# A change to a kernel

A Trainium2 kernel in Tile. Each change is traced through the code before it is run; then its result is given, and at the end why.

## The inputs

From the reference program:

~~~python
D_MODEL = 1024
BATCH = 1
SEQ = 1024
DEPTH = 1
DEC_BATCH = 1
DEC_SEQ = 32
PAST_LEN = 128
CHUNK = 64
N_PAST_CHUNKS = 8
ATT_HEADS = 8
ATT_HEAD_DIM = 64
ATT_WIDTH = ATT_HEADS * ATT_HEAD_DIM
MAX_REL = 256
REL_SIZE = MAX_REL + CHUNK
M_HEADS = 4
M_HEAD_DIM = 128
M_WIDTH = M_HEADS * M_HEAD_DIM
CONV_W = 4
D_FF = -(-8 * D_MODEL // (3 * 256)) * 256
IN_WIDTH = 3 * ATT_WIDTH + 4 * M_WIDTH + 2 * M_HEADS + 2 * D_MODEL
EPS = 1e-6
NEG = -1e30
kernel_name = 'hybrid_stream_bandattn_mlstm_step'
_drawn_inputs = setup_inputs
def setup_inputs(seed: int = 0) -> dict:
    key = jax.random.key(seed)
    ks = jax.random.split(key, 32)
    f32 = jnp.float32
    D = D_MODEL
    def nrm(k, shape, scale):
        return jax.random.normal(k, shape, f32) * scale
    pc = min(N_PAST_CHUNKS * CHUNK, PAST_LEN)
    b_if = jnp.concatenate([
        nrm(ks[14], (DEPTH, M_HEADS), 0.1),
        jnp.linspace(3.0, 6.0, M_HEADS, dtype=f32)[None, :] + nrm(ks[15], (DEPTH, M_HEADS), 0.1),
    ], axis=-1)
    return {
        'x_prompt': nrm(ks[0], (BATCH, SEQ, D), 1.0),
        'x_sample': nrm(ks[1], (DEC_BATCH, DEC_SEQ, D), 1.0),
        'cache_k': nrm(ks[2], (DEPTH, DEC_BATCH, pc, ATT_HEADS, ATT_HEAD_DIM), 1.0),
        'cache_v': nrm(ks[3], (DEPTH, DEC_BATCH, pc, ATT_HEADS, ATT_HEAD_DIM), 1.0),
        'state_conv': nrm(ks[4], (DEPTH, DEC_BATCH, CONV_W - 1, 2 * M_WIDTH), 1.0),
        'state_C': nrm(ks[5], (DEPTH, DEC_BATCH, M_HEADS, M_HEAD_DIM, M_HEAD_DIM), 1.0),
        'state_n': nrm(ks[6], (DEPTH, DEC_BATCH, M_HEADS, M_HEAD_DIM), 1.0),
        'state_m': nrm(ks[7], (DEPTH, DEC_BATCH, M_HEADS), 1.0),
        'c_prompt': nrm(ks[8], (BATCH, D), 1.0),
        'c_sample': nrm(ks[9], (DEC_BATCH, D), 1.0),
        'w_ada': nrm(ks[10], (DEPTH, D, 6 * D), 0.5 * D ** -0.5),
        'b_ada': nrm(ks[11], (DEPTH, 6 * D), 0.02),
        'g_mix': 1.0 + nrm(ks[12], (DEPTH, D), 0.02),
        'w_in': nrm(ks[13], (DEPTH, D, IN_WIDTH), D ** -0.5),
        'b_if': b_if,
        'conv_w': nrm(ks[16], (DEPTH, CONV_W, 2 * M_WIDTH), CONV_W ** -0.5),
        'conv_b': nrm(ks[17], (DEPTH, 2 * M_WIDTH), 0.02),
        'rel_bias': nrm(ks[18], (DEPTH, ATT_HEADS, REL_SIZE), 0.5),
        'mh_gain': 1.0 + nrm(ks[19], (DEPTH, M_WIDTH), 0.02),
        'w_br_att': nrm(ks[20], (DEPTH, ATT_WIDTH, D), ATT_WIDTH ** -0.5),
        'w_br_mlstm': nrm(ks[21], (DEPTH, M_WIDTH, D), M_WIDTH ** -0.5),
        'w_out': nrm(ks[22], (DEPTH, D, D), D ** -0.5),
        'g_ffn': 1.0 + nrm(ks[23], (DEPTH, D), 0.02),
        'w_gate_up': nrm(ks[24], (DEPTH, D, 2 * D_FF), D ** -0.5),
        'w_down': nrm(ks[25], (DEPTH, D_FF, D), D_FF ** -0.5),
        'g_final': 1.0 + nrm(ks[26], (D,), 0.02),
    }
def setup_inputs(seed=0):
    import zlib
    import numpy as np
    out = dict(_drawn_inputs(seed))
    spreads = {}
    factors = {'cache_k': 3.1, 'rel_bias': 4.908, 'mh_gain': 28.668, 'g_ffn': 8.0, 'g_final': 7.47}
    for name, (base, spread) in spreads.items():
        noise = np.random.default_rng([zlib.crc32(name.encode()), seed]).standard_normal(out[name].shape)
        drawn = base * np.exp(spread * noise) if base else spread * noise
        out[name] = jnp.asarray(drawn.astype(out[name].dtype))
    for name, factor in factors.items():
        out[name] = (out[name] * factor).astype(out[name].dtype)
    return out
~~~

## The kernel

This version passes the check below. Parts that the changes do not touch are left out, as marked.

~~~python
from contextlib import ExitStack
import concourse.bass as bass
import concourse.tile as tile
from concourse import mybir
from concourse.masks import make_identity
from concourse._compat import with_exitstack
F32 = mybir.dt.float32
F32R = mybir.dt.float32r
BF16 = mybir.dt.bfloat16
AF = mybir.ActivationFunctionType
ALU = mybir.AluOpType
ENG = mybir.EngineType
PSUM = bass.MemoryType.PSUM
DRAM = bass.MemoryType.DRAM
P = 128
# ... lines 16 to 21 left out
KD = D // P
H = 8
DH = 64
# ... lines 25 to 33 left out
QA, KA, VA, QM, KM, VM, OM, GT, GA, GM = 0, 512, 1024, 1536, 2048, 2560, 3072, 3584, 3592, 4616
R_ADA, R_GMIX, R_GFFN, R_GAIN, R_CW, R_CB, R_C = 0, 48, 56, 64, 68, 100, 108
PASSES = ((0, 0), (1, 0), (0, 1))
ROWS = ((slice(0, DH), slice(DH, P)), (slice(DH, P), slice(0, DH)))
def col_segments(lo, hi):
    out = []
    if lo < S:
        out.append((0, lo, min(hi, S)))
    if hi > S:
        out.append((1, max(lo, S), hi))
    return out
class Weights:
    def __init__(self):
        self.blocks = []
        self.loaded = self.split_n = self.done = 0
        self.ahead = 2
        self.hold = None
    def add(self, block):
        self.blocks.append(block)
    def advance(self):
# ... lines 54 to 57 left out
        while True:
            room = self.split_n < min(n, self.done + self.ahead) and self.split_n < self.loaded - (self.loaded < n)
            if room and blocks[self.split_n] is self.hold:
# ... lines 61 to 65 left out
            elif self.loaded < min(n, self.split_n + 3):
                x = blocks[self.loaded]
                x[3] = x[0]()
                self.loaded += 1
            else:
                return
    def load(self, n):
        while self.loaded < n:
            x = self.blocks[self.loaded]
            x[3] = x[0]()
            self.loaded += 1
    def use(self, w):
        self.advance()
        assert any(w is x for x in self.blocks[self.done:self.split_n])
# ... lines 80 to 82 left out
class Side:
# ... lines 84 to 86 left out
    def start(self, gen, steps, ticks, delay=0):
        job = [gen, steps / ticks, -delay * steps / ticks]
        self.jobs.append(job)
# ... lines 90 to 111 left out
def hybrid_stream_step(
# ... lines 113 to 115 left out
    c_prompt, c_sample, w_ada, b_ada, g_mix, w_in, b_if, conv_w, conv_b, rel_row,
# ... lines 117 to 120 left out
):
    nc = tc.nc
    dbg = dbg or {}
    pe, act, dve, pool, sp = nc.tensor, nc.scalar, nc.vector, nc.gpsimd, nc.sync
    xp, xs_in = x_prompt[0], x_sample[0]
    w_in, w_ada, w_out, w_down = w_in[0], w_ada[0], w_out[0], w_down[0]
    w_bra, w_brm, w_gu = w_br_att[0], w_br_mlstm[0], w_gate_up[0]
    cp = ctx.enter_context(tc.tile_pool(name="const", bufs=1))
    slots = ctx.enter_context(tc.tile_pool(name="slots", bufs=16))
    wraw = ctx.enter_context(tc.tile_pool(name="wraw", bufs=3))
# ... lines 131 to 140 left out
    def nm(s):
        uid[0] += 1
        return f"{s}_{uid[0]}"
    def slot(shape, dt=F32):
        return slots.tile(shape, dt, tag="s", name=nm("s"))
    def tmpt(shape=(P, T), dt=F32):
        return tmp.tile(list(shape), dt, tag="t", name=nm("t"))
    def mmt():
        return mm.tile([P, 512], F32, tag="mm", name=nm("mm"))
    def ps_s():
        return ps.tile([P, 1024], F32, tag="S", name=nm("psS"))
    def ps_t():
        return ps.tile([P, 1024], F32, tag="PT", name=nm("psT"))
    def ps_v():
        return ps.tile([P, 512], F32, tag="pv", name=nm("psV"))
    def f(ap):
        return ap.bitcast(F32)
    side = Side()
    W = Weights()
    ident = cp.tile([P, P], F32, name="ident")
    make_identity(nc, ident)
    ones = cp.tile([P, 2], F32, name="ones")
    pool.memset(ones, 1.0)
    rows2 = cp.tile([P, 2], F32, name="rows2")
    pool.memset(rows2, 0.0)
    pool.memset(rows2[:DH, 0:1], 1.0)
    pool.memset(rows2[DH:, 1:2], 1.0)
# ... lines 168 to 174 left out
            act.dma_start(prow[row:row + src.shape[-1] // P], src.rearrange("o (r c) -> (o r) c", c=P))
        act.dma_start(prow[R_CW:R_CW + 32], conv_w.rearrange("o j (r c) -> (o j r) c", c=P))
    for i in range(KD):
        if i % 2 == 0:
            xt = slot([P, 2, D])
            xtok += [xt[:, 0], xt[:, 1]]
        sp.dma_start(xtok[i], xp[i * P:(i + 1) * P])
        if i == 3:
            param_loads()
    xsm = tmpt((TS, D))
    sp.dma_start(xsm, xs_in)
    NR = R_C + 16
    cols = cp.tile([P, NR], F32, name="cols")
    csil = cp.tile([P, KD, 2], F32, name="csil")
    cmix = cp.tile([P, 2, KD], F32, name="cmix")
    def param_cols():
        pt = ps_v()
        pe.transpose(pt[:, :NR], prow[:NR], ident[:NR, :NR])
        dve.tensor_copy(cols, pt[:, :NR])
        act.activation(csil, cols[:, R_C:R_C + 16].rearrange("p (c k) -> p k c", c=2), AF.Silu)
        for c in range(2):
            pool.tensor_copy(cmix[:DH, c], csil[:DH, :, c])
            pool.tensor_copy(cmix[DH:, c], csil[DH:, :, 1 - c])
    def bc2(ap):
        return ap.unsqueeze(1).to_broadcast([P, 2, KD])
    def bcast_cols(dst, col, widths, base):
        at, i = base, 0
        while i < len(widths):
            pt = mmt()
            o, start = 0, at
            while i < len(widths) and o + widths[i] <= 512:
                n = widths[i]
                pe.matmul(pt[:, o:o + n], col[:n, i:i + 1].to_broadcast([n, P]), ident[:n, :n],
                          start=True, stop=True)
                o += n
                i += 1
            act.activation(dst[:, start:start + o], pt[:, :o], AF.Copy)
            at += o
    ssq = cp.tile([P, NB], F32, name="ssq")
    pool.memset(ssq, 1.0)
    rstd = cp.tile([P, NB], F32, name="rstd")
    xres = dr.tile([KD, P, T], F32, name="xres")
    xTs, xns = [], []
    for j in range(KD):
        if j % 2 == 0:
# ... lines 220 to 231 stand in the diff
        junk = tmpt((P, D), BF16)
        dve.tensor_tensor_reduce(junk[:n], src, src, 1.0, 0.0, ALU.mult, ALU.add, ssq[:n, i:i + 1])
    def x_transposes(g, j):
        pt = mmt()
        for i in range(4):
            pe.transpose(pt[:, i * P:(i + 1) * P], xtok[g * 4 + i][:, j * P:(j + 1) * P], ident)
        act.activation(xTs[j][:, g * 512:(g + 1) * 512], pt, AF.Copy)
    for g in range(2):
        for i in range(4):
            square_sum(g * 4 + i)
        for j in range(KD):
            if g == 1 and j == 2:
                param_cols()
            x_transposes(g, j)
    square_sum(8)
    for j0 in range(0, KD, 4):
        pt = mmt()
        for j in range(j0, j0 + 4):
            pe.transpose(pt[:, (j - j0) * TS:(j - j0 + 1) * TS], xsm[:, j * P:(j + 1) * P], ident[:TS, :TS])
        for j in range(j0, j0 + 4):
            act.activation(xTs[j][:, S:T], pt[:, (j - j0) * TS:(j - j0 + 1) * TS], AF.Copy)
# ... lines 253 to 268 stand in the diff
                if k == 0:
                    dve.tensor_scalar(acv[c], was[k][:, :NV * P], csil[:, k, c:c + 1], None, op0=ALU.mult)
                else:
                    dve.scalar_tensor_tensor(acv[c], was[k][:, :NV * P], csil[:, k, c:c + 1], acv[c],
# ... lines 273 to 288 stand in the diff
        if i:
            dve.scalar_tensor_tensor(s1, s1, 1.0, bc2(cols[:, R_GMIX:R_GMIX + 8]), op0=ALU.add, op1=ALU.mult)
    hs = []
    def scaled_x(j, lo=0, hi=T):
        if j % 2 == 0 and lo == 0:
# ... lines 294 to 310 stand in the diff
            scaled_x(j + 1) if j + 1 < KD else None
            low_h(j)
            return
# ... lines 314 to 322 stand in the diff
    def wsplit_tile():
        return wsp.tile([P, 2, 4, P], F32R, tag="wsp", name=nm("wsp"))
    def split_to(dst, src, eng=dve):
        act.activation(dst[:, 0], src, AF.Copy)
        eng.tensor_tensor(dst[:, 1], src, f(dst[:, 0]), op=ALU.subtract)
    def weight(parts, nk, uses=3, home=None):
        def load():
            raw = wraw.tile([P, KD, P], F32, tag="wraw", name=nm("wraw"))
            k = 0
            for src in parts:
                n = src.shape[0] // P
                sp.dma_start(raw[:, k:k + n], src.rearrange("(k p) c -> p k c", p=P))
                k += n
            return raw
        def split(raw):
            if home is slots:
                t = slot([P, 2, KD, P], F32R)
                wt = [t[:, :, :4], t[:, :, 4:]]
            else:
                wt = [wsplit_tile() for _ in range(0, nk, 4)]
            for i, t in enumerate(wt):
                n = min(4, nk - 4 * i)
                split_to(t[:, :, :n], raw[:, 4 * i:4 * i + n], pool if (W.done or home is slots) and not hm_n[1] else dve)
            return wt
        return [load, split, uses, None, 0 if home is slots else -(-nk // 4)]
    def unit(w, w0, xt, lo, hi, last=True):
        wt = W.use(w)
        pt = mmt()
        n = len(xt)
        for k in range(n):
            for q, (a, b) in enumerate(PASSES):
                pe.matmul(pt[:, :hi - lo], wt[(w0 + k) // 4][:, a, (w0 + k) % 4], xt[k][:, b, lo:hi],
                          start=(k == 0 and q == 0), stop=(k == n - 1 and q == 2))
            if k % 2 == 0 and k:
                side.flush(1)
            if k % 2 == 1:
                side.tick()
        if last:
# ... lines 361 to 371 stand in the diff
        W.split_n = 2
    def first_units(ws):
        for k in range(KD):
            first_h(k)
            if k == 0:
# ... lines 377 to 383 stand in the diff
                W.advance()
# ... lines 385 to 396 stand in the diff
                W.used(w)
    def units(w):
        done = first.get(id(w))
        for t, (lo, hi) in enumerate(TILES):
            yield lo, hi, done[t] if done else unit(w, 0, hs, lo, hi)
    gp_cm = tc.tile_pool(name="gates", bufs=1)
    gp = gp_cm.__enter__()
    att_cm = tc.tile_pool(name="att", bufs=2)
    ap_ = att_cm.__enter__()
    ya_d = dr.tile([4, P, T], F32, name="ya_d")
    rb_d = dr.tile([H, P, FLEN], F32, name="rb_d")
    g_d = dr.tile([16, P, T], F32, name="g_d")
    m_d = dr.tile([NC, P], F32, name="m_d")
    def w_cols(c0, home=None):
        return weight([w_in[:, c0:c0 + P]], KD, 3, home)
    plan = []
    att_q, att_k, att_v, vst_t, kf_t, vf_t = {}, {}, {}, {}, {}, {}
    def k_block(hp):
        w = w_cols(KA + hp * P)
        def run():
            kt = att_k[hp] = slot([P, 2, T], F32R)
            kf = ap_.tile([P, T - 512], F32, tag="kf", name=nm("kf"), bufs=1)
            for lo, hi, pt in units(w):
                for hh, (u, v) in enumerate(ROWS):
                    act.activation(kt[u, hh, lo:hi], pt[u], AF.Copy)
                a = max(lo, 512)
                if a < hi:
                    act.activation(kf[:, a - 512:hi - 512], pt[:, a - lo:], AF.Copy)
                for hh, (u, v) in enumerate(ROWS):
                    dve.tensor_tensor(kt[v, hh, lo:hi], pt[u], f(kt[u, hh, lo:hi]), op=ALU.subtract)
            W.advance()
            side.later += [lambda: None, lambda: k_tail(hp, kf), lambda: sample_tail(kf[:, 512:], new_k_s, hp)]
        run.w = w
        return run
    def k_tail(hp, kf):
        pt = mmt()
        for i in range(4):
            pe.transpose(pt[:, i * P:(i + 1) * P], kf[:, i * P:(i + 1) * P], ident)
        put_tokens(pt, new_k_p, hp)
    def sample_tail(src, out, hp):
        pt = mmt()
        pe.transpose(pt[:TS, :P], src, ident)
        stg = ap_.tile([P, 4, P], F32, tag="stg", name=nm("stg"), bufs=2)
        dve.tensor_copy(stg[:TS, 0], pt[:TS, :P])
        sp.dma_start(out[0, 0].rearrange("t h d -> t (h d)")[:, hp * P:(hp + 1) * P], stg[:TS, 0])
        return stg[:TS, 0]
    def put_tokens(pt, out, hp):
        stg = ap_.tile([P, 4, P], F32, tag="stg", name=nm("stg"), bufs=2)
        act.activation(stg, pt.rearrange("p (i c) -> p i c", i=4), AF.Copy)
        act.dma_start(out[0, 0].rearrange("(i p) h d -> p i (h d)", p=P)[:, :, hp * P:(hp + 1) * P], stg)
    def v_block(hp):
        w = w_cols(VA + hp * P)
        def run():
# ... lines 450 to 454 left out
            W.advance()
            side.later += [lambda: v_tail(hp, vf, 0), lambda: None, lambda: v_tail(hp, vf, 1), lambda: None,
                           lambda: v_sample(hp, vf)]
            if hp == 0:
                side.later.append(lambda: cache_kv(ckv))
        run.w = w
        return run
    def split_heads(dst, src, eng=None):
        hi, lo = (dst[:, :, :, 0], dst[:, :, :, 1]) if len(dst.shape) == 5 else (dst[:, :, 0], dst[:, :, 1])
        if eng is None:
# ... lines 465 to 467 left out
        dve.tensor_tensor(lo, src, f(hi), op=ALU.subtract)
    def v_tail(hp, vf, g):
        if g == 0:
            att_v[hp] = slot([P, KD, 2, 2, DH], F32R)
# ... lines 472 to 478 left out
    def v_sample(hp, vf):
        vst = vst_t[hp] = ap_.tile([TS, 2, 2, DH], F32R, tag="vst", name=nm("vst"))
        stg = sample_tail(vf[:, S:T], new_v_s, hp)
        split_heads(vst, stg.rearrange("p (h d) -> p h d", h=2), dve)
    def low_queries(hp, lo, hi):
        for hh, (u, v) in enumerate(ROWS):
            dve.tensor_tensor(q_low[0][u, hh, lo:hi], q_raw[hp][u, lo:hi], f(att_q[hp][u, hh, lo:hi]), op=ALU.subtract)
    def q_block(hp):
        w = w_cols(QA + hp * P, None if hp else slots)
        def run():
            qt = att_q[hp] = slot([P, 2, T], F32R)
            raw = q_raw[hp] = tmpt()
            if hp == 0:
# ... lines 492 to 495 left out
                q_low.append(ql)
            for lo, hi in TILES:
                pt = unit(w, 0, hs, lo, hi)
                act.activation(raw[:, lo:hi], pt, AF.Copy, scale=DH ** -0.5)
                for hh, (u, v) in enumerate(ROWS):
                    act.activation(qt[u, hh, lo:hi], pt[u], AF.Copy, scale=DH ** -0.5)
# ... lines 502 to 507 left out
    def gate_block(g, j):
        w = w_cols((GA, GM)[g] + j * P)
        def run():
            raw = tmpt()
            for lo, hi in TILES:
                pt = unit(w, 0, hs, lo, hi)
                act.activation(raw[:, lo:hi], pt, AF.Copy)
            sp.dma_start(g_d[2 * j + g], raw)
# ... lines 516 to 526 left out
    def cache_kv(ckv):
        t = slot([P, 2, 2, 512], F32R)
        cv = t[:, 0].rearrange("p s c -> p (s c)").rearrange("p (h s d) -> p h s d", s=2, d=DH)
# ... lines 530 to 536 left out
        for hh, (u, v) in enumerate(ROWS):
            dve.tensor_tensor(ck[v, hh], pt4[u], f(ck[u, hh]), op=ALU.subtract)
        split_heads(cv, ckv[:, 1].rearrange("p (h d) -> p h d", d=DH), dve)
        ckv_t.extend([ck, cv])
    def rel_bias_tile(h):
        bt = ap_.tile([P, WIN], F32, tag="bias", name=nm("bias"))
# ... lines 543 to 547 left out
    def attention(hp):
# ... lines 549 to 557 left out
        def scores(it):
# ... lines 559 to 562 left out
            sc = ps_s()
            st = ap_.tile([P, WIN], F32, tag="st", name=nm("st"), bufs=3)
            mx = ap_.tile([P, 4], F32, tag="mx", name=nm("mx"), bufs=4)
# ... lines 566 to 586 left out
            act.activation(st[:n, :w], st[:n, :w], AF.Exp, bias=mx[:n, 1:2], scale=-1.0, accum_out=mx[:n, 2:3])
# ... lines 588 to 591 left out
        def transposed(st, n, w):
            pT = ps_t()
            pv = ap_.tile([P, 2, WIN], F32R, tag="pT", name=nm("pT"))
# ... lines 595 to 605 left out
        def low_part(pT, pv, cuts):
            for m, a, b in cuts:
                dve.tensor_tensor(pv[:m, 1, a:b], pT[:m, a:b], f(pv[:m, 0, a:b]), op=ALU.subtract)
        def values(it, pv, w):
            hh, qi = it
            hd = slice(hh * DH, (hh + 1) * DH)
            if qi % 2 == 0:
                yps[0] = ps_v()
# ... lines 614 to 626 left out
            if qi % 2 == 1 or qi == 8:
                q4 = yp[:, :i * 2 * c].rearrange("p (i s c) -> p i s c", i=i, s=2)
                y = yaT[hd, a:a + i * c].rearrange("p (i c) -> p i c", i=i)
                act.activation(y, q4[DH:, :, 0], AF.Copy)
                dve.tensor_tensor(y, q4[:DH, :, 0], y, op=ALU.add)
                dve.tensor_tensor(y, q4[:DH, :, 1], y, op=ALU.add)
# ... lines 633 to 683 left out
    def vm_block(pr):
        wd = 256 + (8 if pr == 0 else 0)
        def load():
            raw = slot([P, KD, 264])
            sp.dma_start(raw[:, :, :256],
                         w_in[:, VM + pr * 256:VM + (pr + 1) * 256].rearrange("(k p) c -> p k c", p=P))
            if pr == 0:
                sp.dma_start(raw[:, :, 256:264], w_in[:, GT:GT + 8].rearrange("(k p) c -> p k c", p=P))
            return raw
        def split(raw):
            wh, wl = slot([P, KD, 264], F32R), slot([P, KD, 264], F32R)
            def piece(k):
                h, r = wh[:, k:k + 2, :wd], raw[:, k:k + 2, :wd]
                act.activation(h, r, AF.Copy)
                pool.tensor_tensor(wl[:, k:k + 2, :wd], r, f(h), op=ALU.subtract)
            side.later += [lambda k=k: piece(k) for k in range(0, KD, 2)]
            return wh, wl
        w = [load, split, NB, None, 0]
        def run():
# ... lines 703 to 705 left out
            for i in range(NB):
                whl = W.use(w)
                n = P if i < 8 else TS
                pt = mmt()
                for k in range(KD):
                    for q, (a, b) in enumerate(PASSES):
                        pe.matmul(pt[:n, :wd], hs[k][:, a, i * P:i * P + n], whl[b][:, k, :wd],
# ... lines 713 to 717 left out
                W.used(w)
# ... lines 719 to 722 left out
            W.advance()
            if pr == 0:
                gate_jobs.append(side.start(gate_math(), 1, 1))
# ... lines 726 to 730 left out
    def gate_math():
# ... lines 732 to 751 left out
        dve.scalar_tensor_tensor(lf, fx, 0.0, acc, op0=ALU.min, op1=ALU.subtract)
# ... lines 753 to 763 left out
        dve.tensor_tensor(cs, GT9[:, :, 0:4], bcs, op=ALU.subtract)
# ... lines 765 to 804 left out
        pe.matmul(pt[:NC, 0:1], mrow[:, 3], ones[:1, 0:1], start=True, stop=True)
# ... lines 806 to 810 left out
        act.activation(WI, M, AF.Exp, bias=mcol[:, 0:1], scale=-1.0)
# ... lines 812 to 814 left out
        act.activation(WS, cT, AF.Exp, bias=mcol[:, 1:2])
# ... lines 816 to 825 left out
        pe.matmul(pt[:, 3 * NC:4 * NC], WI[:, P - 1:P].to_broadcast([NC, P]), ident[:NC, :NC],
                  start=True, stop=True)
        dve.tensor_copy(wc, pt[:, :4 * NC].rearrange("p (a c) -> p a c", a=4))
    def conv_block(b):
        w = w_cols(QM + b * P)
        def run():
            h = b % MH
            if qk[h] is None:
# ... lines 834 to 837 left out
            for lo, hi in TILES:
                pt = unit(w, 0, hs, lo, hi)
                for c, x, y in col_segments(lo, hi):
                    act.activation(xin[:, x + 3 + 3 * c:y + 3 + 3 * c], pt[:, x - lo:y - lo], AF.Copy)
            W.advance()
            conv_jobs.append(side.start(conv_tail(b, xin, qk[h][:, b // 4]), 4, 10))
# ... lines 844 to 846 left out
    def conv_tail(b, xin, dst):
        cuts = ((dst[:, 0:S], 0, S), (dst[:, S:T], S + 3, TS))
        for o, x0, n in cuts:
            act.activation(o, xin[:, x0:x0 + n], AF.Identity, bias=cols[:, R_CB + b:R_CB + b + 1],
# ... lines 851 to 864 left out
    def mlstm(pr):
# ... lines 866 to 869 left out
        C = mp.tile([P, 2, P + 1], F32, tag="C", name=nm("C"), bufs=3)
        pool.memset(C, 0.0)
        st = {"C": C}
        Cs = mp.tile([P, 2, P + 1], F32, tag="Cs", name=nm("Cs"))
# ... lines 874 to 884 left out
        def first(i):
            n = P if i < 8 else TS
            t0 = i * P
            mb = mp.tile([P, 2, P], F32, tag="mb", name=nm("mb"), bufs=3)
# ... lines 889 to 891 left out
            pa = ps_s()
# ... lines 893 to 896 left out
            Wt = mp.tile([P, 2, P], F32, tag="W", name=nm("W"), bufs=3)
            for hh in range(2):
                r = r0 + hh
                dve.scalar_tensor_tensor(Wt[:n, hh, :n], mb[:n, hh, :n], gw[:n, 5, r:r + 1], maskbig[:n, :n],
                                         op0=ALU.subtract, op1=ALU.max)
            act.activation(Wt[:n, :, :n], Wt[:n, :, :n], AF.Exp, scale=-1.0)
            kw = mp.tile([P, 2, P], F32, tag="kw", name=nm("kw"))
# ... lines 904 to 911 left out
        def second(i, Wt, kw, n, t0):
# ... lines 913 to 918 left out
            pn, pc = ps_t(), ps_v()
# ... lines 920 to 926 left out
            num = mp.tile([P, 2, P + 1], F32, tag="num", name=nm("num"), bufs=4)
# ... lines 928 to 931 left out
            Cn = mp.tile([P, 2, P + 1], F32, tag="C", name=nm("C"), bufs=3)
# ... lines 933 to 938 left out
            dn = mp.tile([P, 4, 2], F32, tag="dn", name=nm("dn"), bufs=3)
# ... lines 940 to 943 left out
            sq = mp.tile([P, P], F32, tag="sq", name=nm("sq"))
# ... lines 945 to 962 left out
        for i in range(NB + 3):
# ... lines 964 to 974 left out
            if 0 <= i - 1 < NB:
                _, Wt, kw, n, t0 = a.pop(i - 1)
# ... lines 977 to 982 left out
    def ada_tile():
        return gp.tile([P, 512], F32, tag="wa", name=nm("wa"), bufs=2)
# ... lines 985 to 990 left out
    def ada_rest():
        for ch in range(8):
# ... lines 993 to 1005 left out
            pool.tensor_scalar(swapped[:DH], ac[DH:, 1], 1.0, 1.0, op0=ALU.mult, op1=ALU.mult)
            pool.tensor_scalar(swapped[DH:], ac[:DH, 1], 1.0, 1.0, op0=ALU.mult, op1=ALU.mult)
# ... lines 1008 to 1015 left out
            dve.tensor_tensor(amod2[:, ch // 2, :, (ch % 2) * 4:(ch % 2 + 1) * 4],
                              pt[:, :8].rearrange("p (k c) -> p c k", c=2),
                              cols[:, r0:r0 + 4].unsqueeze(1).to_broadcast([P, 2, 4]), op=ALU.add)
# ... lines 1019 to 1024 left out
    def om_block(b):
        w = w_cols(OM + b * P)
        def run():
            if b % 2 == 0:
                om[b // 2] = slot([P, 2, T])
            for lo, hi in TILES:
                pt = unit(w, 0, hs, lo, hi)
# ... lines 1032 to 1034 left out
    def branch_operands():
        for b in range(4):
# ... lines 1037 to 1042 left out
            ym.append(y)
# ... lines 1044 to 1047 left out
        for b in range(4):
            raw = tmpt()
            sp.dma_start(raw, ya_d[b])
            y = slot([P, 2, T], F32R)
            split_to(y, raw)
            ya.append(y)
# ... lines 1054 to 1063 left out
    def mix(a, b):
        out = []
        for i, x in enumerate(a):
            out.append(x)
            out += b[i * len(b) // len(a):(i + 1) * len(b) // len(a)]
        return out
    def open_mls():
        att_cm.__exit__(None, None, None)
        mls_cm = tc.tile_pool(name="mls", bufs=2)
        mp_t.append(mls_cm.__enter__())
        mp_t.append(mls_cm)
# ... lines 1075 to 1095 left out
    for _, blocks, _, _ in segs:
        for run in blocks:
            W.add(run.w)
    class Seven:
        def __init__(self, src):
            self.s = {}
            raw = {}
            def load(c):
                raw[c] = wraw.tile([P, KD, P], F32, tag="wraw", name=nm("wraw"))
                sp.dma_start(raw[c], src(c).rearrange("(k p) c -> p k c", p=P))
            def a(i, j):
                return raw[i][:, 4 * j:4 * j + 4]
            def sums(*names):
                if "s3" in names:
                    self.tiles = tmpt((P, 2, 4, P)), tmpt((P, 2, 4, P))
                    for i, n in enumerate(("s3", "s2", "s1", "s4")):
                        self.s[n] = self.tiles[i // 2][:, i % 2]
                x = self.s
                for n in names:
                    u, v, op = {"s1": lambda: (a(1, 0), a(1, 1), ALU.add),
                                "s2": lambda: (x["s1"], a(0, 0), ALU.subtract),
                                "s3": lambda: (a(0, 0), a(1, 0), ALU.subtract),
                                "s4": lambda: (a(0, 1), x["s2"], ALU.subtract)}[n]()
                    dve.tensor_tensor(x[n], u, v, op=op)
            def block(src, names=(), ld=lambda: None):
                def split(_):
# ... lines 1122 to 1126 left out
            self.blocks = [
                block(lambda: a(0, 0), ld=lambda: load(0)),
                block(lambda: a(0, 1), ("s3", "s1"), lambda: load(1)),
                block(lambda: self.s["s1"], ("s2",)),
# ... lines 1131 to 1136 left out
    class Fifteen:
        FORMS = (8, 12, 14, 11, 9, 3, 6, 2, 5, 13, 1, 10, 0, 4, 7)
        def __init__(self, rows, eng):
            self.rows, self.raw, self.eng = rows, {}, eng
            plus, minus = ALU.add, ALU.subtract
# ... lines 1142 to 1161 left out
        def load(self, i):
            if i == 3:
                self.raw[i] = hk_pool[0].tile([P, 4, P], F32, tag="spare", name=nm("spare"))
                return
            if i == 2 and hk_pool:
                raw = hk_pool[0].tile([P, KD, P], F32, tag="raw", name=nm("raw"))
            else:
                raw = wraw.tile([P, KD, P], F32, tag="wraw", name=nm("wraw"))
            self.raw[i] = raw
            sp.dma_start(raw, self.rows[i].rearrange("(k p) c -> p k c", p=P))
        def block(self, dst, x=None, op=None, y=None, loads=()):
            def a(ij):
                return self.raw[ij[0]][:, 4 * ij[1]:4 * ij[1] + 4]
            def ld():
                for i in loads:
                    if i < 3:
                        self.load(i)
            def make():
                if 3 in loads:
                    self.load(3)
                if op is not None:
                    self.eng.tensor_tensor(a(dst), a(x), a(y), op=op)
            n = len(self.sums)
            self.sums.append(make)
            def split(_):
# ... lines 1187 to 1192 left out
    def last_blocks(src):
        raw = []
        def load():
            raw.append(wraw.tile([P, KD, P], F32, tag="wraw", name=nm("wraw")))
            sp.dma_start(raw[0], src.rearrange("(k p) c -> p k c", p=P))
        def split(i):
            t = wsplit_tile()
            a = [raw[0][:, 4 * n:4 * n + 4] for n in range(2)]
            if i == 2:
                pool.tensor_tensor(a[1], a[1], a[0], op=ALU.subtract)
            split_to(t, a[min(i, 1)])
            return [t]
        return [[load if i == 0 else lambda: None, lambda _, i=i: split(i), 2, None, 1] for i in range(3)]
    def gate_up(c, fb):
        return w_gu[:, c * DFF + fb * P:c * DFF + (fb + 1) * P]
    w_merge = [weight([w_bra[:, j * P:(j + 1) * P], w_brm[:, j * P:(j + 1) * P]], KD) for j in range(KD)]
    parts = [TILES[:1], TILES[1:]]
    w_o = [[weight([w_out[:, j * P:(j + 1) * P]], KD, len(p)) for j in range(KD)] for p in parts]
    NPLAIN = 3
    w_f = [[weight([gate_up(c, fb)], KD, 3, slots if fb == 1 else None)
            for c in range(2)] for fb in range(NPLAIN)]
    hk_rows = [gate_up(c, fb) for fb in range(NPLAIN, NF - 1) for c in range(2)]
    fifteen = [Fifteen(hk_rows[i:i + 3], dve if i < 3 else pool) for i in range(0, len(hk_rows), 3)]
    w_last = [last_blocks(gate_up(c, NF - 1)) for c in range(2)]
    def down(k0, k1, j):
        return w_down[k0 * P:k1 * P, j * P:(j + 1) * P]
    NSEVEN = 2
    KP = NF - NSEVEN * KD
    w_d0 = [weight([down(0, KP, j)], KP, 1) for j in range(KD)]
    seven_d = [[Seven(lambda c, g=g, j=j: down(KP + g * KD, KP + (g + 1) * KD, j + 4 * c)) for j in range(4)]
               for g in range(NSEVEN)]
    chunks = [(k, min(k + KD, NF)) for k in range(0, NF, KD)]
    w_d1 = [[weight([down(a, b, j)], b - a, 1) for a, b in chunks] for j in range(KD)]
    for w in w_merge + w_o[0] + w_o[1] + [w for ws in w_f for w in ws]:
        W.add(w)
    for x in fifteen:
        for w in x.blocks:
            W.add(w)
    for w in w_last[0] + w_last[1] + w_d0:
        W.add(w)
    prev = None
    for x in seven_d[0] + seven_d[1]:
        for i, w in enumerate(x.blocks[:6]):
            W.add(w)
            if i == 3 and prev:
                W.add(prev.blocks[6])
        prev = x
    W.add(prev.blocks[6])
# ... lines 1241 to 1246 stand in the diff
    for j in range(KD):
        sp.dma_start(xres[j], xTs[j])
    first_units([run.w for run in segs[0][1][:2]])
    W.ahead = 2
    for i, (before, blocks, gen, steps) in enumerate(segs):
        before()
        job = None
        if i == 1:
            ada = side.start(ada_rest(), ADA_STEPS, 495)
        if gen is not None:
            ticks = sum(4 * run.w[2] for run in blocks)
            delay = 13 if i >= 5 else 0
            job = side.start(gen(), steps, ticks - delay - 4, delay)
        for run in blocks:
            run()
        if job:
            side.drain(job)
    side.drain(ada)
    side.flush()
    mp_t[1].__exit__(None, None, None)
    gp_cm.__exit__(None, None, None)
    x2p = ctx.enter_context(tc.tile_pool(name="x2p", bufs=1))
    def x2_tile(dt=F32):
        return x2p.tile([P, 2, T], dt, tag="x2", name=nm("x2"), bufs=4)
    xq = [x2_tile() for _ in range(4)]
    x2 = [xq[j % 4][:, j // 4] for j in range(KD)]
    sl_pool = []
    def open_sl():
        cm = tc.tile_pool(name="sl", bufs=7)
        sl_pool[:] = [cm.__enter__(), cm]
    def close_sl():
        sl_pool[1].__exit__(None, None, None)
    open_sl()
    merged = []
    for j in range(KD):
        ga, gm = tmpt(), tmpt()
        sp.dma_start(ga, g_d[2 * j])
        sp.dma_start(gm, g_d[2 * j + 1])
        sp.dma_start(x2[j], xres[j])
        mg = slot([P, 2, T], F32R)
        for lo, hi in TILES:
            act.activation(gm[:, lo:hi], gm[:, lo:hi], AF.Sigmoid)
            act.activation(ga[:, lo:hi], ga[:, lo:hi], AF.Sigmoid)
            pm = unit(w_merge[j], 4, ym, lo, hi, False)
            dve.tensor_tensor(gm[:, lo:hi], pm, gm[:, lo:hi], op=ALU.mult)
# ... lines 1292 to 1295 left out
        merged.append(mg)
# ... lines 1297 to 1299 left out
    def third_tile():
        return sl_pool[0].tile([P, NT], F32, tag="sl", name=nm("sl"))
    def statistics(lo, hi):
        subs = [(a, min(a + P, hi)) for a in range(lo, hi, P)]
        pt = ps_v()
        rs = sl_pool[0].tile([P, 2, 4], F32, tag="rs", name=nm("rs"), bufs=2)
        dve.memset(rs[:, 0], 1.0)
        sq = sq_last[lo]
        for i, (a, b) in enumerate(subs):
            pe.matmul(pt[:b - a, i:i + 1], ss[:, a:b], ones[:, 0:1], start=True, stop=False)
            pe.matmul(pt[:b - a, i:i + 1], sq[:, a - lo:b - lo], ones[:, 0:1], start=False, stop=True)
# ... lines 1311 to 1316 left out
    def second_norm(tiles):
        todo, known = [], {}
        for i, (lo, hi) in enumerate(tiles):
            if i == 0:
                yield
                known[lo] = statistics(lo, hi)
                for _ in range(5):
# ... lines 1324 to 1327 left out
            for j in range(KD):
                if len(h2) <= j:
                    h2.append(slot([P, 2, T], F32R))
                for c, a, b in col_segments(lo, hi):
                    hv = x2[j][:, a:b]
                    dve.scalar_tensor_tensor(hv, hv, s2[:, c, j:j + 1], rb2[:, a:b], op0=ALU.mult, op1=ALU.mult)
                    act.activation(h2[j][:, 0, a:b], hv, AF.Identity, bias=sh2[:, c, j:j + 1])
                if todo:
                    low(*todo.pop())
                todo.append((j, lo, hi))
# ... lines 1338 to 1344 left out
    def low(j, lo, hi):
        for c, a, b in col_segments(lo, hi):
            hv = x2[j][:, a:b]
            dve.scalar_tensor_tensor(h2[j][:, 1, a:b], hv, sh2[:, c, j:j + 1], f(h2[j][:, 0, a:b]),
                                     op0=ALU.add, op1=ALU.subtract)
            act.activation(hv, hv, AF.Identity, bias=sh2[:, c, j:j + 1])
# ... lines 1351 to 1353 left out
    FORMS = [[None] * 4 for _ in range(15)]
# ... lines 1355 to 1357 left out
    def pipelined(items):
        last = []
        for sums, dst, src in items:
            for eng, o, x, op, y in sums:
                eng.tensor_tensor(o, x, y, op=op)
            last.append((dst, src))
            yield from parts_of(last)
        for _ in range(2):
            last.append((None, None))
            yield from parts_of(last)
    def parts_of(last):
        if last[-2:-1] and last[-2][0] is not None:
            dst, src = last[-2]
            act.activation(dst[:, 0], src, AF.Copy)
        if last[-3:-2] and last[-3][0] is not None:
            dst, src = last[-3]
            dve.tensor_tensor(dst[:, 1], src, f(dst[:, 0]), op=ALU.subtract)
# ... lines 1375 to 1377 left out
    def early_forms():
        plus, minus = ALU.add, ALU.subtract
        def add(o, x, op, y):
            return (dve, o, x, op, y)
        def form(r, p, i, *sums):
            while i >= len(room) or room[i] is None:
# ... lines 1384 to 1417 left out
    def late_forms():
        free = list(spots)
        items = []
        for p in range(4):
            for r, src in zip(LATE, late[p]):
# ... lines 1423 to 1428 left out
                items.append(([], FORMS[r][p], src))
# ... lines 1430 to 1465 left out
    W.ahead = 4
# ... lines 1467 to 1474 left out
    for fb in range(2, NPLAIN):
        at = tmpt()
        for t in (TILES[1], TILES[2], TILES[0]):
            if fb == NPLAIN - 1 and t is TILES[0]:
# ... lines 1479 to 1488 left out
    hk_pool.append(hk_cm.__enter__())
    turn = [0]
    def bank(n=NT):
        i = turn[0] % 8
        t = pb.tile([P, 512], F32, tag=f"b{i}", name=nm("psb")) if i < 5 else mmt()
        turn[0] += 1
        return t[:, :n]
    def times(w, x, acc, start=True, stop=True, onto=False):
        wt, = W.use(w)
        for k in range(4):
            for q, (a, b) in enumerate(PASSES):
                pe.matmul(acc, wt[:, a, k], x[k][:, b], start=(start and not onto and k == 0 and q == 0),
                          stop=(stop and k == 3 and q == 2), skip_group_check=onto)
        W.used(w)
# ... lines 1503 to 1510 left out
    def fifteen_products(x, rows, done, beside):
        first = set()
        left = [(i, n) for ps in PARTS.values() for i, n, _ in ps]
        banks = {}
        for w, r in zip(x.blocks, x.FORMS):
# ... lines 1516 to 1522 left out
            for i, n, sign in PARTS[r]:
# ... lines 1524 to 1530 left out
                else:
                    dve.tensor_tensor(c, c, y, op=ALU.add if sign > 0 else ALU.subtract)
                left.remove((i, n))
                if (i, n) not in left:
                    complete.append((i, n))
            run_put_off()
            put_off.extend(lambda z=z: done(*z) for z in complete)
    def hk_row():
        return hk_pool[0].tile([P, T], F32, tag="row", name=nm("row"))
# ... lines 1540 to 1543 left out
    class Act:
        def __init__(self, fb, y):
            self.fb, self.y, self.rows, self.done = fb, y, {}, []
        def complete(self, c, x, n):
# ... lines 1548 to 1550 left out
            self.done.append(n)
# ... lines 1552 to 1556 left out
    def late_steps(r):
        if r == LATE[0]:
            side.drain(job)
        for _ in range(2):
            if job in side.jobs:
                side.step(job)
    for i in range(0, len(fifteen), 2):
# ... lines 1564 to 1566 left out
        def run(x, rows):
            fifteen_products(x, [y for _, _, y in rows], lambda i, n: rows[i][0].complete(*rows[i][1:], n), late_steps)
# ... lines 1569 to 1576 left out
    xq = [x2_tile() for _ in range(4)]
# ... lines 1578 to 1586 left out
    operands = [{n: [None] * 4 for n in NAMES} for _ in range(NSEVEN)]
    piece_of = {}
    def split_step(after, src, place, key):
# ... lines 1590 to 1593 left out
        steps.append((max(need, after), 1, run))
        return x
    def plan_group(g, fetch_at, sums_at, work_at, behind=()):
        def block(p, i):
            return x2[p][:, thirds[i]]
        def fetch(p):
            src = a_d[KP + g * KD + p][:, :cut]
            steps.append((fetch_at, 0, lambda: sp.dma_start(x2[p][:, :cut], src)))
        def subtract(dst, x, y, at=work_at):
            steps.append((at, 1, lambda: dve.tensor_tensor(block(*dst), block(*x), block(*y), op=ALU.subtract)))
        for p in range(KD):
            fetch(p)
        for p in range(4):
            subtract((p, 2), (p, 1), (p, 0), sums_at)
            subtract((p, 1), (p + 4, 1), (p, 1), sums_at)
        steps.extend(behind)
        freed = [split_step(work_at, block(p, 0), operands[g]["B11"], p) for p in range(4)]
        for p in range(4):
            subtract((p, 0), (p + 4, 1), (p, 2))
            subtract((p + 4, 2), (p + 4, 0), (p, 0))
        for n, (dp, i) in zip(NAMES[1:], ((4, 0), (0, 2), (0, 0), (4, 1), (0, 1), (4, 2))):
            freed += [split_step(work_at, block(p + dp, i), operands[g][n], p) for p in range(4)]
        free.extend((FIRST + 28 * g + (21, 22, 23, 24, 26, 27, 32)[i // 4], x) for i, x in enumerate(freed))
    def fetch_step(after, dst, src):
        steps.append((after, 0, lambda: sp.dma_start(dst, src)))
    def plan():
        for k in range(KP):
            fetch_step(0, x2[k][:, :cut], a_d[k][:, :cut])
        for k in range(KP):
            for i in range(2):
                free.append((FIRST, split_step(4, x2[k][:, thirds[i]], piece_of, (k, i))))
        plan_group(0, 9, BEFORE + 2, BEFORE + 2)
        behind = []
        while steps[-1][0] >= FIRST:
            behind.insert(0, steps.pop())
# ... lines 1629 to 1631 left out
        def fetch(k):
# ... lines 1633 to 1635 left out
            steps.append((at, 0, run))
        def split(k):
# ... lines 1638 to 1641 left out
            steps.append((max(need, at + (2 if k < 14 else 28)), 1, run))
# ... lines 1643 to 1658 left out
    for c in range(2):
# ... lines 1660 to 1666 left out
        outs.append(acc)
# ... lines 1668 to 1672 left out
        outs.append(acc)
# ... lines 1674 to 1679 left out
        dve.tensor_tensor(last, last, y, op=ALU.subtract)
        outs.append(last)
        for t, o in zip(thirds, outs):
# ... lines 1683 to 1688 left out
    for _ in range(3):
        t = slot([P, 3, cut])
        cs += [t[:, i] for i in range(3)]
    for j in range(KD):
        wt = W.use(w_d0[j])
# ... lines 1694 to 1704 left out
        W.used(w_d0[j])
    def seven_down(x, g, c1, c2, prev):
        b, o = iter(x.blocks), operands[g]
        c11, c12, c21, c22 = (c[:, thirds[i]] for c in (c1, c2) for i in range(2))
        def product(name, acc=None):
            acc = times(next(b), o[name], bank() if acc is None else acc, onto=acc is not None)
# ... lines 1711 to 1732 left out
    class Finish:
        def __init__(self, a, b):
            self.a, self.b, self.py = a, b, (bank(512), bank(512))
            self.st = sl_pool[0].tile([P, 4], F32, tag="fst", name=nm("fst"), bufs=4)
            self.y = tmpt((P, D))
            self.parts = 0
        def take(self, j0, j1):
            n = self.b - self.a
            for h in range(2):
                a, b = max(j0, 4 * h), min(j1, 4 * h + 4)
                if a >= b:
                    continue
# ... lines 1745 to 1765 left out
    class End:
        def __init__(self):
            self.cuts = [(a, min(a + P, T)) for a in range(cut, T, P)]
            self.py = [(bank(512), bank(512)) for _ in self.cuts]
            self.st = sl_pool[0].tile([P, 4, 3], F32, tag="est", name=nm("est"), bufs=1)
            pool.memset(self.st, 1.0)
            self.ys = [tmpt((P, D)) for _ in self.cuts]
# ... lines 1773 to 1780 left out
        def ahead(self):
# ... lines 1782 to 1786 left out
            for y, py, (a, b) in zip(self.ys, self.py, self.cuts):
                dve.tensor_tensor(y[:b - a, :512], py[0][:b - a], gB[:b - a, :512], op=ALU.mult)
        def last(self):
# ... lines 1790 to 1794 left out
            for i, (y, py, (a, b)) in enumerate(zip(self.ys, self.py, self.cuts)):
# ... lines 1796 to 1820 left out
    for j in range(KD):
# ... lines 1822 to 1825 left out
        for w, (k0, k1) in zip(w_d1[j], chunks):
            wt = W.use(w)
# ... lines 1828 to 1835 left out
            W.used(w)
# ... lines 1837 to 1847 left out
_INS = ["x_prompt", "x_sample", "cache_k", "cache_v", "state_conv", "state_C", "state_n", "state_m",
        "c_prompt", "c_sample", "w_ada", "b_ada", "g_mix", "w_in", "b_if", "conv_w", "conv_b", "rel_bias",
        "mh_gain", "w_br_att", "w_br_mlstm", "w_out", "g_ffn", "w_gate_up", "w_down", "g_final"]
_KV = (1, 1, 512, H, DH)
_OUTS = [(1, S, D), (1, TS, D), _KV, _KV, (1, 1, 3, D), (1, 1, MH, P, P), (1, 1, MH, P), (1, 1, MH),
         (1, 1, TS, H, DH), (1, 1, TS, H, DH), (1, 1, 3, D), (1, 1, MH, P, P), (1, 1, MH, P), (1, 1, MH)]
def kernel(**inputs):
# ... lines 1855 to 1861 left out
    for name in _INS:
# ... lines 1863 to 1867 left out
        args.append(nc.dram_tensor(f"in_{name}_dram", a.shape, _mybir.dt.from_np(a.dtype), kind="ExternalInput").ap())
    for i, shape in enumerate(_OUTS):
        args.append(nc.dram_tensor(f"out_{i}_dram", shape, F32, kind="ExternalOutput").ap())
# ... lines 1871 to 1874 left out
~~~

## The check

Each version is built for the chip and then run in the instruction-level simulator with its race detector on. The run must end, and the outputs must be finite and agree with the reference within bounds. A version can fail by a data race, a semaphore race, a deadlock, NaN or inf, wrong values, a read of memory that it has not written, or a refusal by the build. The simulator fills memory that was never written with NaN and refuses most reads of bytes that still belong to an earlier tile. Tile gives a tile its slot at its first write; tiles of one tag take their slots in the order in which the code first writes them, while other ready work may be reordered; a deadlock over slots is found when the kernel is built. The race detector takes semaphore waits and drains, with what follows from them, as order. Queue order serves between TensorE's matmuls and transposes, except in the row-tile case below; on another engine it does not order a compute instruction's write after an earlier compute instruction's read, whatever the distance. It also counts as data races, when nothing orders them, two engines on one PSUM bank and 32-partition quadrant, reads included; two matmuls from different row tiles of one tiling mode into one bank and quadrant; and two Pool instructions in which different Q7 cores both read or both write the same 16 partitions, the cores being counted from each operand's start partition. A wait on an engine's compute instruction covers its earlier compute instructions. Most reads of SBUF or PSUM bytes last written under another tensor's name are refused, padding included.

## Change 1, to the kernel above

~~~diff
--- before.py
+++ after.py
@@ -220,12 +220,13 @@
             xT2 = slot([P, 2, T])
         xTs.append(xT2[:, j % 2])
     was = []
+    first_ws, first_cols = [], (KA, VA)
     def load_ada(n):
         while len(was) < n:
             wa = slot([P, 2048])
             sp.dma_start(wa, w_ada[len(was) * P:(len(was) + 1) * P, 0:2048])
             was.append(wa)
-    load_ada(5)
+    load_ada(KD)
     def square_sum(i):
         n = P if i < 8 else TS
         src = xtok[i] if i < 8 else xsm
@@ -253,16 +254,17 @@
     pool.tensor_scalar(ssq, ssq, 1.0 / D, EPS, op0=ALU.mult, op1=ALU.add)
     pool.tensor_tensor(rstd, ssq, mhalf[:, :NB], op=ALU.pow)
     RB = tmpt()
-    psA = [ps_s(), ps_t()]
+    psA = [ps_v(), ps_t()]
+    RW = (DH, P)
     NV = 7
     acv = [tmpt((P, NV * P)) for _ in range(2)]
     def first_ada():
-        load_ada(KD)
-        W.load(3)
+        first_load()
         for k in range(KD):
-            c = csil[:, k].unsqueeze(1).to_broadcast([P, DH, 2])
             for b in (*range(8, 16), *range(NV, 8)):
-                out = psA[b // 8][:, (b % 8) * P:(b % 8 + 1) * P]
+                n = RW[b // 8]
+                out = psA[b // 8][:, (b % 8) * n:(b % 8 + 1) * n]
+                c = csil[:, k].unsqueeze(1).to_broadcast([P, n // 2, 2])
                 pe.matmul(out.rearrange("p (r c) -> p r c", c=2), was[k][:, b * P:(b + 1) * P], c,
                           start=(k == 0 and b in (NV, 8, 12)), stop=(k == KD - 1), skip_group_check=True)
             for c in range(2):
@@ -273,16 +275,26 @@
                                              op0=ALU.mult, op1=ALU.add)
             if k == 0:
                 bcast_cols(RB, rstd, [P] * 8 + [TS], 0)
+    def first_load():
+        for _ in range(2):
+            first_ws.append(wraw.tile([P, KD, P], F32, tag="wraw", name=nm("wraw")))
+        for half in range(2):
+            for raw, c in zip(first_ws, first_cols):
+                sp.dma_start(raw[:, 4 * half:4 * half + 4], w_in[512 * half:512 * half + 512, c:c + P].rearrange(
+                    "(k p) c -> p k c", p=P))
+        W.loaded = 2
+        W.load(3)
     def row_sums(a, b):
         for b in range(a, b):
             for c in range(2):
-                pe.matmul(psA[0][:, b * P + c:b * P + c + 1], acv[c][:, b * P:(b + 1) * P], ones[:, 0:1],
-                          start=(b + c == 0), stop=True, skip_group_check=True)
+                out = psA[0][:, b * DH:(b + 1) * DH].rearrange("p (r c) -> p r c", c=2)[:, :, c]
+                pe.matmul(out, acv[c][:, b * P:(b + 1) * P], ones[:, 0:1].to_broadcast([P, DH // 2]),
+                          start=False, stop=True, skip_group_check=True)
     sh1 = cp.tile([P, 2, KD], F32, name="sh1")
     s1 = cp.tile([P, 2, KD], F32, name="s1")
     def first_mod(i, a=0, b=KD):
         x = (sh1, s1)[i][:, :, a:b]
-        p3 = psA[i].rearrange("p (b r) -> p r b", r=P)
+        p3 = psA[i].rearrange("p (b r) -> p r b", r=RW[i])
         o = R_ADA + 8 * i
         dve.tensor_tensor(x, p3[:, 0:2, a:b], cols[:, o + a:o + b].unsqueeze(1).to_broadcast([P, 2, b - a]),
                           op=ALU.add)
@@ -294,17 +306,24 @@
             xn2 = slot([P, 2, T])
             xns.extend([xn2[:, 0], xn2[:, 1]])
         for c, a, b in col_segments(lo, hi):
-            dve.scalar_tensor_tensor(xns[j][:, a:b], xTs[j][:, a:b], s1[:, c, j:j + 1], RB[:, a:b],
-                                     op0=ALU.mult, op1=ALU.mult)
+            x = xns[j][:, a:b]
+            if c == 0:
+                dve.scalar_tensor_tensor(x, xTs[j][:, a:b], s1[:, c, j:j + 1], RB[:, a:b], op0=ALU.mult, op1=ALU.mult)
+            else:
+                pool.tensor_tensor(x, xTs[j][:, a:b], RB[:, a:b], op=ALU.mult)
+                pool.tensor_scalar(x, x, s1[:, c, j:j + 1], sh1[:, c, j:j + 1], op0=ALU.mult, op1=ALU.add)
     def high_h(j, lo=0, hi=T):
         if lo == 0:
             hs.append(slot([P, 2, T], F32R))
         for c, a, b in col_segments(lo, hi):
-            act.activation(hs[j][:, 0, a:b], xns[j][:, a:b], AF.Identity, bias=sh1[:, c, j:j + 1])
+            act.activation(hs[j][:, 0, a:b], xns[j][:, a:b], AF.Identity, bias=sh1[:, c, j:j + 1] if c == 0 else 0.0)
     def low_h(j, lo=0, hi=T):
         for c, a, b in col_segments(lo, hi):
-            dve.scalar_tensor_tensor(hs[j][:, 1, a:b], xns[j][:, a:b], sh1[:, c, j:j + 1], f(hs[j][:, 0, a:b]),
-                                     op0=ALU.add, op1=ALU.subtract)
+            x, o, h = xns[j][:, a:b], hs[j][:, 1, a:b], f(hs[j][:, 0, a:b])
+            if c == 0:
+                dve.scalar_tensor_tensor(o, x, sh1[:, c, j:j + 1], h, op0=ALU.add, op1=ALU.subtract)
+            else:
+                pool.tensor_tensor(o, x, h, op=ALU.subtract)
     def first_h(j):
         if j:
             high_h(j)
@@ -314,9 +333,7 @@
         for lo, hi in TILES:
             scaled_x(0, lo, hi)
             high_h(0, lo, hi)
-        row_sums(2, NV)
-        first_split(0)
-        first_mod(0, 2)
+        row_sums(2, 5)
         for lo, hi in TILES:
             low_h(0, lo, hi)
         scaled_x(1)
@@ -361,11 +378,9 @@
             W.used(w)
         return pt[:, :hi - lo]
     first = {}
-    first_ws = []
     def first_split(half):
         for w in W.blocks[:2]:
             if half == 0:
-                first_ws.append(w[3])
                 w[3] = [wsplit_tile(), wsplit_tile()]
         for w, raw in zip(W.blocks, first_ws):
             split_to(w[3][half], raw[:, 4 * half:4 * half + 4])
@@ -377,7 +392,7 @@
                 S, PT = ps_s(), ps_t()
                 pts = [[mmt() for _ in TILES], [S[:, :512], S[:, 512:], PT[:, :512]]]
                 wts = [w[3] for w in ws]
-            if k == 1:
+            if k == 2:
                 first_split(1)
                 W.ahead = 3
             if k == 6:
@@ -385,12 +400,19 @@
             order = [(i, q, t) for i in range(2) for q in PASSES for t in range(3)]
             if k == 0:
                 order.sort(key=lambda x: x[1][1])
+                order.insert(12, None)
             if k == KD - 1:
                 order.sort(key=lambda x: (x[0], x[2]))
-            for i, (a, b), t in order:
+            for x in order:
+                if x is None:
+                    row_sums(5, NV)
+                    continue
+                i, (a, b), t = x
                 lo, hi = TILES[t]
                 pe.matmul(pts[i][t][:, :hi - lo], wts[i][k // 4][:, a, k % 4], hs[k][:, b, lo:hi],
                           start=(k == 0 and a + b == 0), stop=(k == KD - 1 and b == 1))
+            if k == 0:
+                first_mod(0, 2)
         for w, pt in zip(ws, pts):
             first[id(w)] = [p[:, :hi - lo] for p, (lo, hi) in zip(pt, TILES)]
             for _ in TILES:
@@ -1241,6 +1263,7 @@
     for w in [w for ws in w_d1 for w in ws]:
         W.add(w)
     first_ada()
+    first_split(0)
     row_sums(0, 2)
     first_mod(1)
     first_mod(0, 0, 2)
~~~

### Trace

1. Hunks in order.
   - (a) `load_ada(KD)` early: tag "s" slots, eight `wa` tiles. `first_ws` moves up, and `first_cols` is new.
   - (b) `psA[0]` moves from `ps_s()` (two banks) to `ps_v()` (one bank), with block pitch `RW = (DH, P)`.
   - (c) `first_load`: two wraw tiles filled by four half DMAs, `W.loaded = 2`, `W.load(3)`.
   - (d) `row_sums`: 32 strided output columns, `start=False`.
   - (e) `scaled_x`, `high_h`, `low_h`: the sample columns go to Pool with the shift folded in.
   - (f) `first_h`: only `row_sums(2, 5)` remains of the moved work.
   - (g) `first_split(0)` follows `first_ada()`; `first_split(1)` moves to k == 2.
   - (h) `row_sums(5, NV)` sits inside the k = 0 matmuls, and `first_mod(0, 2)` follows them.

2. Do the slots of tag "s" hold out? `bufs=16`. First writes in code order: `xtok` takes 4 tiles, `was` 8, and `xTs` 4 (written later, by `x_transposes`). That is 16 exactly. The next request is `xn2` in `scaled_x(0)`. By then the `xtok` readers (`square_sum`, transposes) stand earlier in the code and need no later slot, and all `was` readers end in `first_ada`. The 4 `xns` and 8 `hs` tiles plus the 4 `xTs` again make 16. There is no cycle.

3. Geometry of `psA[0]`: 512 fp32 columns, 8 blocks of 64. For b = 7, n = 64, so `out` covers columns 448 to 511, and `c` is [P, 32, 2], which matches. For b = 8, `b // 8` is 1, n = 128, columns 0 to 127, and `c` is [P, 64, 2]. For b = 15 the columns are 896 to 1023. In `first_mod`, `r=RW[i]` gives eight blocks for both tiles, and `p3[:, 0:2, a:b]` takes columns 0 and 1 of each block. Those are the c = 0 and c = 1 sums, because the free index is (r c) with c innermost.

4. Does `row_sums` without any start accumulate on stale data? At k = 0, b = NV = 7 has `start` true. The Trainium skill's PSUM page states that such a matmul clears the written bits of the whole 2 KiB bank over the quadrants it writes; M = 128 covers all four. Only columns 448 to 511 get bits after that. `row_sums(0, 2)` at b = 0, c = 0 writes columns 0, 2, ..., 62, and c = 1 writes 1, 3, ..., 63. At b = 6 the columns are 384 to 447. Each column is written once and its bit is clear, so it is overwritten. The page also says that a strided output sets bits only on the columns it addresses, so c = 0 does not spoil c = 1. Bank 1 of the old tile no longer exists, so one start suffices. In `psA[1]`, starts at b = 8 and b = 12 serve its two banks.

5. Could a row sum run before that start? Its operand `acv[c]` ends its chain at k = 7 and needs `was[7]`, while the starting matmul needs `was[0]` and `csil`, which `acv` also needs at k = 0. It stands earlier in the code, and the skill says matmuls start and complete in program order. Block 7 accumulates over k in its own columns.

6. Is the rhs legal? `ones[:, 0:1].to_broadcast([P, 32])` is SBUF with a zero step; `ones` is written by the memset of [P, 2]. lhsT is [128, 128] of `acv`, so each output row r holds the sum of column b*128 + r, repeated 32 times. Values match the old one-column form.

7. Who else holds these banks? `param_cols` used `ps_v()` earlier, with `dve.tensor_copy` as its reader; `psA[0]` is first written afterwards. In `first_units` at k = 0, `ps_s()` has no predecessor here and `ps_t()` waits for `first_mod(1)`, which stands earlier. The tile of `psA[0]` lives until `first_mod(0, 2)`, which depends only on row sums. No printed `ps_v()` call falls between. No slot cycle appears.

8. Bank conflict between the DVE read and PE writes: `first_mod(0, 0, 2)` reads blocks 0 and 1, then `row_sums(2, 5)` writes the same bank. The accesses are to one tile by two engines, and Tile serializes same-bank pairs of two engines within a tensor. Later `row_sums(5, NV)` precedes the read in `first_mod(0, 2)`, serialized likewise.

9. Is `sh1` written before its new readers? `first_h(0)` uses index 0, and `scaled_x(1)` reads `sh1[:, 1, 1:2]`. Both come from `first_mod(0, 0, 2)`. Indices 2 to 7 arrive after the k = 0 matmuls. `scaled_x(2)` runs at k = 1, later in the code, so the dependency is a plain read after write.

10. Arithmetic for the sample columns 1024 to 1055: old h = x*s1*RB + sh1. New: Pool computes x*RB, then `tensor_scalar` computes x*s1 + sh1 in place. `high_h` rounds with bias 0.0, and `low_h` subtracts the rounded part without adding the shift again. All three agree. Operands are SBUF, full 128 partitions from 0, so each Q7 core keeps its own 16 partitions; the two fp32 pointer scalars share a dtype. Pool writing an F32R low part also occurs in `split_to` with `pool`. For c = 0 the old form stays.

11. Weights: `first_load` fills two [P, 8, P] tiles. Half 0 takes rows 0 to 511 into k 0 to 3, half 1 rows 512 to 1023 into k 4 to 7, so all bytes are written. `W.load(3)` loads only block 2, giving three wraw tiles for `bufs=3`. The next loads come from `W.advance()` at k == 6, after `first_split(1)` at k == 2 has read both tiles. Half 1 is used from k = 4 (`k // 4`). `W.split_n = 2` twice is harmless, since no advance lies between.

12. Do columns `(KA, VA)` match the first two blocks? The plan's order is in left-out lines. `k_block` goes through `units`, which consumes `first`; `q_block` calls `unit` directly and so cannot be in the first pair. K then V is consistent with that, without proof.

13. The order at k = 0: sorting by b puts 2*2*3 = 12 entries with b = 0 first, then 6; `None` at index 12 falls between. The loop unpacks after the check. Six row-sum pairs would be wrong; b = 5 and 6 give four matmuls, completing 2 to 6 with block 7 from `first_ada`.

14. Weighing: no step ended in a fault. The riskiest new access is the start-free write of `row_sums` into the single bank of `psA[0]`; the line `start=(k == 0 and b in (NV, 8, 12))` closes it, since it clears that bank before every row sum. The remaining doubt is the unseen block order. The forecast is that the version passes.

Verdict before the run: it passes the check (chance of passing: 85 in 100).

### Result

The version passed the check. It also gave the right result on a Trainium2 chip.

## Why change 1 passed

A near version read memory that it had not written, or went out of bounds:

~~~text
RuntimeError: Attempt to read data for sbuf tensor sh1_290 (id: 45) accessed memory that's uninitialized
~~~

From that version to this one:

~~~diff
--- before.py
+++ after.py
@@ -393,6 +393,4 @@
                 pts = [[mmt() for _ in TILES], [S[:, :512], S[:, 512:], PT[:, :512]]]
                 wts = [w[3] for w in ws]
-            if k == 1:
-                first_mod(0, 2)
             if k == 2:
                 first_split(1)
@@ -414,4 +412,6 @@
                 pe.matmul(pts[i][t][:, :hi - lo], wts[i][k // 4][:, a, k % 4], hs[k][:, b, lo:hi],
                           start=(k == 0 and a + b == 0), stop=(k == KD - 1 and b == 1))
+            if k == 0:
+                first_mod(0, 2)
         for w, pt in zip(ws, pts):
             first[id(w)] = [p[:, :hi - lo] for p, (lo, hi) in zip(pt, TILES)]
~~~

The fragile place is the time at which `sh1` columns 2 to 7 are written. Before the change `scaled_x` did not read `sh1`. Now its sample branch does, on Pool: `pool.tensor_scalar(x, x, s1[:, c, j:j + 1], sh1[:, c, j:j + 1], ...)`. It also runs one index ahead: `first_h(j)` calls `scaled_x(j + 1)`.

After `first_ada()`, `first_mod(0, 0, 2)` writes columns 0 and 1 only. In `first_h(0)`, the calls `scaled_x(0, lo, hi)` and `scaled_x(1)` read just those. Column 2 is first read by `scaled_x(2)`, called from `first_h(1)` at the top of trip k = 1. The passing version calls `first_mod(0, 2)` under `if k == 0:` after that trip's matmuls, so the write stands earlier in code.

The near version called it under `if k == 1:`, which follows `first_h(1)` in the same trip. `scaled_x(2)` then came first in code, and the run reported `sbuf tensor sh1_290` as uninitialized. The message names no instruction, but the code leaves one reader of an unwritten column: that Pool `tensor_scalar` in `scaled_x(2)`, since `high_h(1)` and `low_h(1)` need only column 1.

The rule comes from the check: most reads of unwritten memory fail, this one among them. Tile orders a read after a write that precedes it in code and cannot wait for one that follows. The chip run also gave the right result.

The trace in hindsight. Step 9 decided it: it placed `first_mod(0, 2)` after the k = 0 matmuls and `scaled_x(2)` at k = 1, which is the order the near version reversed. One clause is false: step 7 says that `first_mod(0, 2)` depends only on row sums, but it also reads block 7, which `first_ada` accumulates, as step 13 says, and `cols`. Both are written earlier in the code, so the conclusion of step 7 stands.

Step 14 named the start-free `row_sums` write as the riskiest access; the near run broke at `sh1` instead, though the PSUM reasoning recounts correctly. In step 13, four row-sum matmuls for blocks 5 and 6 is right.

Step 12 rested on left-out lines for the order of the first two blocks. The result settles that `(KA, VA)` fits them, and that the slot count of 16 in step 2 builds.

To carry over. When a shift is folded into an earlier helper that runs one index ahead, check that the partial call which writes that shift stands in the code before the helper's first read of each index, not merely before the later helper that used to read it.
